# A change to a kernel

A Trainium2 kernel in raw Bass. Each change is traced through the code before it is run; then its result is given, and at the end why.

## The inputs

From the reference program:

~~~python
D_MODEL = 1024
BATCH = 1
SEQ = 1024
DEPTH = 1
DEC_BATCH = 8
DEC_SEQ = 8
PAST_LEN = 4096
PAGE_SIZE = 128
MIX_W = D_MODEL
POOL_W = MIX_W // 2
POOL_WINDOWS = (2, 4, 8, 16)
N_POOL_GROUPS = len(POOL_WINDOWS)
POOL_GROUP_W = POOL_W // N_POOL_GROUPS
POOL_HIST = max(POOL_WINDOWS) - 1
N_HEADS = 8
V_DIM = (MIX_W - POOL_W) // N_HEADS
NOPE_DIM = 64
ROPE_DIM = 32
Q_LORA = D_MODEL // 4
KV_LORA = D_MODEL // 4
IN_W = POOL_W + Q_LORA + KV_LORA + ROPE_DIM
D_FF = 4 * D_MODEL
N_MOD = 6
ROPE_BASE = 10000.0
EPS = 1e-6
Q_BLOCK = 128
SOFTMAX_SCALE = 1.0 / math.sqrt(NOPE_DIM + ROPE_DIM)
NEG_INF = -1e30
kernel_name = "hymba_pool_mla_adaln_decode_step"
_drawn_inputs = setup_inputs
def setup_inputs(seed: int = 0) -> dict:
    key = jax.random.key(seed)
    ks = jax.random.split(key, 32)
    f32 = jnp.float32
    n_pages = PAST_LEN // PAGE_SIZE
    n_used = DEC_BATCH * n_pages
    n_phys = n_used + n_used // 4
    nrm = lambda k, shape, s: jax.random.normal(k, shape, f32) * s
    page_table = jax.random.permutation(ks[0], n_phys)[:n_used].reshape(DEC_BATCH, n_pages).astype(jnp.int32)
    return {
        "x_prompt": nrm(ks[1], (BATCH, SEQ, D_MODEL), 1.0),
        "x_sample": nrm(ks[2], (DEC_BATCH, DEC_SEQ, D_MODEL), 1.0),
        "cache_latent": nrm(ks[3], (DEPTH, n_phys, PAGE_SIZE, KV_LORA), 1.0),
        "cache_krope": nrm(ks[4], (DEPTH, n_phys, PAGE_SIZE, ROPE_DIM), 1.0),
        "state_pool": nrm(ks[5], (DEPTH, DEC_BATCH, POOL_HIST, POOL_W), 1.0),
        "page_table": page_table,
        "c_prompt": nrm(ks[6], (BATCH, D_MODEL), 1.0),
        "c_sample": nrm(ks[7], (DEC_BATCH, D_MODEL), 1.0),
        "w_mod": nrm(ks[8], (DEPTH, D_MODEL, N_MOD * D_MODEL), 0.5 * D_MODEL ** -0.5),
        "b_mod": nrm(ks[9], (DEPTH, N_MOD * D_MODEL), 0.02),
        "g_mix": 1.0 + nrm(ks[10], (DEPTH, D_MODEL), 0.05),
        "w_in": nrm(ks[11], (DEPTH, D_MODEL, IN_W), D_MODEL ** -0.5),
        "g_q": 1.0 + nrm(ks[12], (DEPTH, Q_LORA), 0.05),
        "w_uq": nrm(ks[13], (DEPTH, Q_LORA, N_HEADS, NOPE_DIM + ROPE_DIM), Q_LORA ** -0.5),
        "g_kv": 1.0 + nrm(ks[14], (DEPTH, KV_LORA), 0.05),
        "w_uk": nrm(ks[15], (DEPTH, KV_LORA, N_HEADS, NOPE_DIM), KV_LORA ** -0.5),
        "w_uv": nrm(ks[16], (DEPTH, KV_LORA, N_HEADS, V_DIM), KV_LORA ** -0.5),
        "w_pool": nrm(ks[17], (DEPTH, N_POOL_GROUPS, POOL_GROUP_W, POOL_GROUP_W), POOL_GROUP_W ** -0.5),
        "pool_scale": 1.0 + nrm(ks[18], (DEPTH, POOL_W), 0.1),
        "w_out": nrm(ks[19], (DEPTH, MIX_W, D_MODEL), MIX_W ** -0.5),
        "g_mlp": 1.0 + nrm(ks[20], (DEPTH, D_MODEL), 0.05),
        "w_up": nrm(ks[21], (DEPTH, D_MODEL, D_FF), D_MODEL ** -0.5),
        "w_down": nrm(ks[22], (DEPTH, D_FF, D_MODEL), D_FF ** -0.5),
        "g_final": 1.0 + nrm(ks[23], (D_MODEL,), 0.05),
    }
def setup_inputs(seed=0):
    import zlib
    import numpy as np
    out = dict(_drawn_inputs(seed))
    spreads = {}
    factors = {'cache_latent': 8.0,
     'cache_krope': 8.0,
     'g_q': 8.0,
     'w_uk': 2.96,
     'pool_scale': 3.03,
     'g_mlp': 2.741}
    for name, (base, spread) in spreads.items():
        noise = np.random.default_rng([zlib.crc32(name.encode()), seed]).standard_normal(out[name].shape)
        drawn = base * np.exp(spread * noise) if base else spread * noise
        out[name] = __import__('jax').numpy.asarray(drawn.astype(out[name].dtype))
    for name, factor in factors.items():
        out[name] = (out[name] * factor).astype(out[name].dtype)
    return out
~~~

## The kernel

This version passes the check below. Parts that the changes do not touch are left out, as marked.

~~~python
from contextlib import ExitStack
import concourse.bass as bass
from concourse import mybir
F32 = mybir.dt.float32
F32R = mybir.dt.float32r
I32 = mybir.dt.int32
U32 = mybir.dt.uint32
ALU = mybir.AluOpType
ACT = mybir.ActivationFunctionType
AX_X = mybir.AxisListType.X
P = 128
D = 1024
KD = D // P
TP = 1024
PT = TP // P
NB, NS = 8, 8
TS = NB * NS
T = TP + TS
TT = PT + 1
H = 8
DN, DR, DV = 64, 32, 64
DQ = DN + DR
C = 256
CC = C // P
POOL = 512
NG = 4
WINDOWS = (2, 4, 8, 16)
HIST = 15
PADL = 16
# ... lines 30 to 32 left out
WT = C + C + DR
# ... lines 34 to 36 left out
BLOCKS = ((0, 384), (384, 384), (768, 320))
PL = TP - BLOCKS[2][0]
NV = 76
V_MIX, V_MLP, V_FIN, V_POOL = 48, 56, 64, 72
K_ID, K_MASK, K_NEW, K_COS, K_SIN, K_CNT, K_OFF, K_ALL = 0, 128, 256, 320, 608, 896, 960, 965
NT = H * PT
# ... lines 43 to 49 stand in the diff
BLK = 512
TILES = BLK // P
NPAIR = KEYS // (2 * BLK)
HALF = KEYS // 2
M_SH1, M_SC1, M_G1, M_SH2, M_SC2, M_G2 = (KD * j for j in range(6))
ORDER = (0, 2, 1)
# ... lines 56 to 78 left out
def tile_rows(t):
    return P if t < PT else TS
class Chain:
    def __init__(self, eng, sem):
        self.eng, self.sem, self.n = eng, sem, 0
# ... lines 84 to 87 left out
def build(nc, x_p, x_s, cache_lat, cache_kr, state, table, c_p, c_s, w_mod, b_mod, g_mix, w_in, g_q, w_uq,
# ... lines 89 to 93 left out
    def sem(name):
        if name not in sems:
            sems[name] = ctx.enter_context(nc.semaphore(name))
        return sems[name]
# ... lines 98 to 105 left out
    R0 = H0 + 2 * KD * T * 4
    END = 229368
    def at(name, shape, dt, offset):
        n = 4
        for s in shape[1:]:
            n *= s
        assert offset + n <= END, (name, offset + n - END)
        return nc.alloc_sbuf_tensor_at(name, list(shape), dt, offset=offset)
# ... lines 114 to 122 left out
    ident = sm("ident", [P, P])
    ident_r = sm("ident_r", [P, P], F32R)
    mask_r = sm("mask_r", [P, P], F32R)
    ones = sm("ones", [P, P])
    modT = sm("modT", [P, 48, 10])
    vecT = sm("vecT", [P, NV])
    A1_at = small[0]
    A1 = sm("A1", [P, KD, 9])
    A2_at = small[0]
    A2 = sm("A2", [P, KD, 9])
    eps = sm("eps", [P, 1])
# ... lines 134 to 154 left out
    xstage = at("xstage", [P, TT, D], F32, R0)
    cst = at("cst", [P, K_ALL], F32, R0 + 36864)
    crow = at("crow", [9, D], F32, R0 + 40960)
    vrow = at("vrow", [NV, P], F32, R0 + 45056)
    cT = at("cT", [P, KD, 9], F32, R0 + 45568)
    cE = at("cE", [P, KD, 9], F32, R0 + 46080)
    ptab = at("ptab", [P, NB], I32, R0 + 46592)
    pf = at("pf", [P, NB], F32, R0 + 46656)
    hist = at("hist", [NB * HIST, POOL], F32, R0 + 47104)
    t_s = at("t_s", [P, KD, TS], F32, R0 + 49152)
# ... lines 165 to 175 stand in the diff
    latT_lo = at("latT_lo", [P, CC, T], F32R, R0 + 8704)
    cqT_hi = at("cqT_hi", [P, CC, T], F32R, R0 + 17408)
    cqT_lo = at("cqT_lo", [P, CC, T], F32R, R0 + 26112)
    v_all = at("v_all", [P, PT, H * DV], F32, R0 + 17408)
    wg_hi = at("wg_hi", [P, 2, KD * P], F32R, R0 + 34816)
    wg_lo = at("wg_lo", [P, 2, KD * P], F32R, R0 + 43008)
    raw = at("raw", [P, 2, 2 * WT], F32, R0 + 51200)
    hist_p = at("hist_p", [HIST, POOL], F32, R0 + 51200)
    hist_s = at("hist_s", [TS, POOL], F32, R0 + 53248)
    ue_p = at("ue_p", [P, NG, PADL + TP], F32, X0)
    ue_s = at("ue_s", [P, NG, NB, HIST + NS], F32, X0 + 16640)
    wq_hi = at("wq_hi", [P, CC, H * DQ], F32R, R0 + 61440)
    wq_lo = at("wq_lo", [P, CC, H * DQ], F32R, R0 + 67584)
    pa = at("pa", [P, PADL + TP], F32, R0)
# ... lines 190 to 210 left out
    siluT = at("siluT", [P, KD, 32], F32, R0 + 59904)
# ... lines 212 to 265 left out
    def bank(i):
        return psa[:, 512 * i:512 * i + 512]
# ... lines 268 to 287 left out
    def mod_matmuls(pe, silu, w, out, chunks=range(KD)):
        for c in chunks:
            rows = slice(32 * (c % 4), 32 * (c % 4) + 32)
            mm = pe.matmul(out[rows, :], silu[:, c, :], w[:, c, :], start=(c < 4), stop=(c >= 4))
        return mm
    def mod_turn(pe, row, out):
        for m in range(4):
            mm = pe.matmul(out[:, 9 * m:9 * m + 9], row[:, m * P:m * P + P], pick[:, :], start=True, stop=True)
        return mm
# ... lines 297 to 299 left out
    def _(sp):
        sp.dma_start(cst[:, :], consts).then_inc(sem("consts"), 16)
        for k, (t0, t1) in enumerate(X_LOADS):
            if t0 < PT:
                sp.dma_start(xstage[:, t0:t1, :], x_p.rearrange("(t p) n -> p t n", p=P)[:, t0:t1, :]).then_inc(sem(f"xin{k}"), 16)
            else:
# ... lines 306 to 315 stand in the diff
            elif j == 8:
# ... lines 317 to 323 stand in the diff
              .then_inc(sem(f"tile_dma{k}"), 16)
        load_mod(0)
        load_mod(1)
        load_raw(0)
# ... lines 328 to 340 stand in the diff
        load_raw(4)
        load_raw(5)
        sp.wait_ge(sem("x_kept"), 16)
        sp.wait_ge(sem("h_ready"), 25)
        sp.dma_start(wq_raw[:, :, :], w_uq.rearrange("(k p) n -> p k n", p=P)).then_inc(sem("wq_in"), 16)
        for j in range(6, 10):
            load_raw(j)
        sp.dma_start(pool_s[:, 0:HIST - NS, :], state[:, NS:HIST, :]).then_inc(sem("stored"), 16)
        sp.wait_ge(sem("latents"), TT)
        sp.dma_start(lat_p.rearrange("(t p) c -> p t c", p=P), lat[:, 0:PT, :]).then_inc(sem("lat_out"), 16)
        sp.dma_start(lat_s, lat[0:TS, PT, :]).then_inc(sem("lat_out"), 16)
        sp.dma_start(kr_p.rearrange("(t p) c -> p t c", p=P), krot[:, 0:PT, :]).then_inc(sem("lat_out"), 16)
        sp.dma_start(kr_s, krot[0:TS, PT, :]).then_inc(sem("lat_out"), 16)
        for t in range(TT):
            sp.wait_ge(sem("q_rotated"), t + 1)
            sp.dma_start(q_scr[t, :tile_rows(t), :], qst[:tile_rows(t), t % 2, :]).then_inc(sem(f"tile_out{t % 2}"), 16)
# ... lines 357 to 373 left out
        for b in range(NB):
            sp.dma_start(pool_s[b, HIST - NS:HIST, :], hist_s[b * NS:b * NS + NS, :]).then_inc(sem("stored"), 16)
        sp.wait_ge(sem("stored"), 16 * (2 + NB))
        barrier(sp, 1)
        def mods_in(hh):
            sp.wait_ge(sem("mod_mm"), hh + 4)
# ... lines 380 to 388 left out
        sp.dma_start(qs[:, :], q_scr[PT, 0:TS, :]).then_inc(sem("s4_in"), 16)
# ... lines 390 to 423 left out
        for p in range(3):
            for j, t in enumerate(TILES_OF[p]):
                y = 3 * p + j
                sp.wait_ge(sem("left"), TT + y + 1)
                sp.wait_ge(sem("right"), TT + y + 1)
                dst = y_p[t * P:t * P + P, :] if t < PT else y_s
                sp.dma_start(dst, yst[:tile_rows(t), y % YSLOTS, :]).then_inc(sem(f"tile_dma{y % YSLOTS}"), 16)
        for y in range(TT - YSLOTS, TT):
            sp.wait_ge(sem(f"tile_dma{y % YSLOTS}"), stored(y))
    @block.gpsimd
    def _(g):
        chain = Chain(g, sem("pool_chain"))
        def split(hi, lo, src):
# ... lines 437 to 452 stand in the diff
        g.wait_ge(sem("tile_turned"), 2 * TT)
        g.wait_ge(sem("x_sq"), TT)
        for j in range(4):
            split_raw(j)
        g.wait_ge(sem("h_ready"), 25)
        g.wait_ge(sem("hist_turned"), 1)
# ... lines 459 to 461 left out
        split(wq_hi[:, :, :], wq_lo[:, :, :], wq_raw[:, :, :]).then_inc(sem("wq_split"), 1)
        for j in range(6, 10):
            split_raw(j)
        g.wait_ge(sem("u_ev"), NG)
        g.wait_ge(sem("d_raw"), 1)
        g.wait_ge(sem("split"), 10)
        sums = ((pc, pc_s), (pd, pd_s))
        src, src_s = ue_p[:, NG - 1, :], ue_s[:, NG - 1, :, :]
# ... lines 470 to 482 left out
        g.tensor_tensor(pc_s[:, :, HIST:], pc_s[:, :, HIST:], src_s[:, :, HIST:], ALU.subtract).then_inc(sem("split"), 1)
        def split_wuk(p):
# ... lines 485 to 487 left out
            split(wuk_hi[:, :, :], wuk_lo[:, :, :], wuk_raw[:, :, :]).then_inc(sem("wuk_split"), 1)
# ... lines 489 to 512 left out
        def raw_in(q):
            g.wait_ge(sem(f"w_in{q % 2}"), 16 * (q // 2 + 1))
            return wraw[:, q % 2, :]
        def split_wo(n):
# ... lines 517 to 521 left out
            split(hi, lo, raw_in(n)).then_inc(sem("w_split"), 1)
        def split_up(i, f):
# ... lines 524 to 530 left out
            split(hi, lo, raw_in(up_job(i, f))).then_inc(sem("w_split"), 1)
        def split_down(i, c):
            g.wait_ge(sem("unit_mm"), wo_unit_at(2, KD - 1) + 1 if i == 0 else down_unit_at(i - 1, 2, KD - 1) + 1)
            split(wd_hi[:, c, :], wd_lo[:, c, :], raw_in(down_job(i, c))).then_inc(sem("w_split"), 1)
# ... lines 535 to 550 left out
            for f in range(FG):
                split_up(i, f)
            for c in range(FG):
                split_down(i, c)
    @block.tensor
# ... lines 556 to 626 stand in the diff
                pe.wait_ge(sem("hist_ev"), 1)
            if m < 3:
                pe.wait_ge(sem("latents"), 7 + m)
            if m >= 2:
                pe.wait_ge(sem("u_ev"), m - 1)
# ... lines 632 to 640 left out
        def turn_latents(t):
# ... lines 642 to 649 left out
            pe.transpose(bank(4 + 3 * (t % 2))[0:DR, 0:n], krot[:n, t, :], ident[:n, :n]).then_inc(sem("turned"), 1)
# ... lines 651 to 663 left out
        pe.wait_ge(sem("latents"), TT)
# ... lines 665 to 676 left out
        def pool_map(g):
            if g == 0:
                pe.wait_ge(sem("split"), 10)
# ... lines 680 to 689 left out
        pe.wait_ge(sem("split"), 9)
# ... lines 691 to 705 left out
        def turn_q(hh, w):
# ... lines 707 to 711 left out
            elif w == 0:
                pe.wait_ge(sem("mod_ev"), 3 + hh)
# ... lines 714 to 782 left out
        def mods(hh, chunks):
            if chunks[0] == 0:
# ... lines 785 to 789 left out
                else:
                    pe.wait_ge(sem("mod_ev"), 4 + hh)
# ... lines 792 to 794 left out
            if chunks[-1] == KD - 1:
                mm.then_inc(sem("mod_mm"), 1)
        def mods_back(hh):
            pe.wait_ge(sem("mod_row"), hh + 5)
            mod_turn(pe, modrow2[:, :], bank(3)).then_inc(sem("mod_turned"), 1)
# ... lines 800 to 838 left out
        pe.transpose(bank(7)[0:64, 0:NS], mask_new[:, :], ident[0:NS, 0:NS]).then_inc(sem("mask_mm"), 1)
# ... lines 840 to 897 left out
        def turn_probs(b, j):
# ... lines 899 to 905 left out
            if j == NPAIR - 1:
# ... lines 907 to 910 left out
                pe.transpose(bank(7)[0:NS, 64:128], s_sb[0:64, b % 2, HALF:], ident[0:64, 0:64]).then_inc(sem("pn_mm"), 1)
# ... lines 912 to 976 left out
        def total(p):
# ... lines 978 to 981 left out
            pe.matmul(bank(7)[:, :N], ones[:, :], hsq[:, 0, c0:c0 + N], start=True, stop=True).then_inc(sem("n_total"), 1)
        def up_unit(i, f, p):
# ... lines 984 to 989 left out
            for c in range(KD):
                if i == 0 and f == 0:
                    pe.wait_ge(sem("h_ready"), 25 + KD * p + c + 1)
# ... lines 993 to 1015 left out
        def turn_half(p, j, half, out):
            t = TILES_OF[p][j]
            n = tile_rows(t)
            pe.wait_ge(sem("x_scaled"), KD * p + 4 * half + 4)
# ... lines 1020 to 1049 left out
        for i in range(GROUPS):
# ... lines 1051 to 1054 left out
            for p in range(3):
                for n in range(KD):
                    last = i == GROUPS - 1
                    down_unit(i, p, n)
                    if last and p >= 1 and n == 1:
                        pe.wait_ge(sem("right"), TT + 3 * (p - 1))
                        tile_totals(p - 1, bank(7))
                    if last and p >= 1 and n >= 2:
                        j, half = (n - 2) // 2, n % 2
                        if half:
                            pe.wait_ge(sem("left"), TT + 3 * (p - 1) + j + 1)
                        elif j == 0:
                            pe.wait_ge(sem("n_root"), 3 + p)
                        else:
                            pe.wait_ge(sem("right"), TT + 3 * (p - 1) + j)
# ... lines 1070 to 1074 left out
        pe.wait_ge(sem("right"), TT + 6)
# ... lines 1076 to 1078 left out
    def _(act):
        chain = Chain(act, sem("act_chain"))
        act.dma_start(crow[0:1, :], c_p).then_inc(sem("vec_in"), 16)
        act.dma_start(crow[1:9, :], c_s).then_inc(sem("vec_in"), 16)
        r = 0
        for vec, n in ((b_mod, 48), (g_mix, KD), (g_mlp, KD), (g_final, KD), (pool_scale, NG)):
            act.dma_start(vrow[r:r + n, :], vec).then_inc(sem("vec_in"), 16)
# ... lines 1086 to 1088 left out
                act.dma_start(ptab[q:q + 4 * PAGES - 3:4, :], table.rearrange("b g -> g b")).then_inc(sem("table_in"), 16)
        def x_in(t):
            n = tile_rows(t)
            act.wait_ge(sem(f"xin{X_LOAD_OF[t]}"), 16)
            if t >= 1:
                act.wait_ge(sem("x_sq"), t)
# ... lines 1095 to 1125 stand in the diff
        def token_squares(t):
            n = tile_rows(t)
            act.wait_ge(sem("tok_mm"), t + 1)
            for half in range(2):
                chain(act.activation(junk[:n, :], bank(2 * (t % 3) + half)[:n, 0:C], ACT.Square,
# ... lines 1131 to 1151 stand in the diff
                n = PL if b == 2 else N
                ev = act.activation(ue_p[:, m, PADL + c0:PADL + c0 + n], bank(U_BANKS[m][b])[:, 0:n], ACT.Copy)
            act.activation(up_new[:, m, :], bank(U_BANKS[m][2])[:, PL - HIST:PL], ACT.Copy)
            act.activation(us_new[:, m, :], bank(U_BANKS[m][2])[:, PL:PL + TS], ACT.Copy)
            ev = act.activation(ue_s[:, m, :, HIST:],
                                bank(U_BANKS[m][2])[:, PL:PL + TS].rearrange("p (b s) -> p b s", b=NB), ACT.Copy)
            ev.then_inc(sem("u_ev"), 1)
        def turned_hi(t):
            n = tile_rows(t)
            tok = slice(t * P, t * P + n)
            act.wait_ge(sem("turned"), t + 1)
            pack = bank(2 + t % 2).rearrange("p (k n) -> p k n", k=4)
            act.activation(cqT_hi[:, :, tok], pack[:, 0:2, 0:n], ACT.Copy)
            act.activation(latT_hi[:, :, tok], pack[:, 2:4, 0:n], ACT.Copy)
            kr_dst = krr[DN:DQ, tok] if t < PT else krn[DN:DQ, :]
            act.activation(kr_dst, bank(4 + 3 * (t % 2))[0:DR, 0:n], ACT.Copy).then_inc(sem("turned_hi"), 1)
        def pool_in_hi(g):
            if g == 3:
                act.wait_ge(sem("split"), 11)
# ... lines 1171 to 1195 left out
        act.wait_ge(sem("split"), 10)
        act.activation(hist_p[:, :], bank(4)[0:HIST, :], ACT.Copy).then_inc(sem("hist_new"), 1)
        pool_in_hi(3)
        for g in range(NG):
# ... lines 1200 to 1204 left out
            for b, (c0, N) in blocks():
                act.activation(cat[:, g, c0:c0 + N], bank(POOL_BANKS[g % 2][b])[:, 0:N], ACT.Copy,
                               scale=vecT[:, V_POOL + g:V_POOL + g + 1]).then_inc(sem("pool_ev"), 1)
        barrier(act, 1)
        def rope_hi(u):
            act.activation(kT_hi[DN:DQ, u, :], krr[DN:DQ, 0:TP], ACT.Copy).then_inc(sem("kr_hi"), 1)
        def q_hi(hh, w):
            act.wait_ge(sem("q_turned"), 2 * hh + w + 1)
            if hh >= 2:
                act.wait_ge(sem("s_mm"), PT * (hh - 1))
            act.activation(qT_hi[:, hh % 2, 512 * w:512 * w + 512], bank(3 if hh else 3 - w)[0:DQ, :], ACT.Copy, scale=SCALE)\
               .then_inc(sem("q_hi"), 1)
        def k_hi(m):
            p, w = m // 2, m % 2
            act.wait_ge(sem("k_mm"), m + 1)
            if p >= 2:
                act.wait_ge(sem("s_mm"), PT * (2 * p - 2))
            for u in range(2):
                act.activation(kT_hi[0:DN, (2 * p + u) % 4, 512 * w:512 * w + 512],
                               bank(3 if p else w)[u * DN:u * DN + DN, :], ACT.Copy).then_inc(sem("k_hi"), 1)
# ... lines 1225 to 1233 left out
        def out_lo(hh, w):
# ... lines 1235 to 1237 left out
            act.activation(o_lo[:, w, :], bank(2)[DV:P, :], ACT.Copy).then_inc(sem("o_lo_done"), 1)
        def exponentials(i):
# ... lines 1240 to 1244 left out
            act.activation(prob[:, i % 3, 0:n], psa[:, 2048 + 1024 * (i % 2):2048 + 1024 * (i % 2) + n], ACT.Exp,
                           bias=nmx[:, i % 4:i % 4 + 1], accum_out=den[:, i % 4:i % 4 + 1]).then_inc(sem("exp"), 1)
# ... lines 1247 to 1253 left out
        for i in range(NT):
# ... lines 1255 to 1265 left out
            if t == 7:
                act.wait_ge(sem("mod_mm"), hh + 5)
                act.activation(modrow2[:, :], bank(3), ACT.Copy).then_inc(sem("mod_row"), 1)
# ... lines 1269 to 1286 left out
        def keys_turned(n, h):
# ... lines 1288 to 1290 left out
            act.activation(kt[:, n % 2, h, 0, :], bank((4 * n + 2 * h) % 3), ACT.Copy).then_inc(sem("kt_a"), 1)
# ... lines 1292 to 1298 left out
        def probs_turned(b, j):
# ... lines 1300 to 1303 left out
            act.activation(pT[:, j % 2, :, :, :].rearrange("p t h q -> p (t h q)"), bank(5), ACT.Copy).then_inc(sem("p5_ev"), 1)
            if j == NPAIR - 1:
# ... lines 1306 to 1308 left out
                act.activation(pTn[:, :], bank(7)[0:NS, 64:128], ACT.Copy).then_inc(sem("pn_ev"), 1)
# ... lines 1310 to 1330 left out
        def cat_high(p):
            c0, N = BLOCKS[ORDER[p]]
            for c in range(KD):
                act.activation(hhi[:, c, c0:c0 + N], cat[:, c, c0:c0 + N], ACT.Copy).then_inc(sem("cat_hi"), 1)
# ... lines 1335 to 1347 left out
        def root(p):
# ... lines 1349 to 1352 left out
            act.activation(rr1[:, :N], bank(7)[:, :N], ACT.Sqrt, bias=eps[:, :], scale=1.0 / D).then_inc(sem("n_root"), 1)
        def norm_high(p):
            c0, N = BLOCKS[ORDER[p]]
            base = 25 + (0, 8, 17)[p]
            if ORDER[p] == 2:
                act.wait_ge(sem("n_t"), base + 1)
                act.activation(hhi[:, :, TP:T], cat[:, :, TP:T], ACT.Copy).then_inc(sem("n_hi"), 1)
# ... lines 1360 to 1385 left out
        def y_left(p, j, out):
# ... lines 1387 to 1392 left out
            act.activation(yst[:n, y % YSLOTS, 0:512], out[:n, :], ACT.Copy, scale=rr2[:n, 2 * y:2 * y + 1])\
               .then_inc(sem("left"), 1)
# ... lines 1395 to 1415 left out
    def _(v):
        chain = Chain(v, sem("dve_chain"))
        tt = v.tensor_tensor
        v.wait_ge(sem("consts"), 16)
        v.tensor_copy(ident[:, :], cst[:, K_ID:K_ID + P])
        v.tensor_copy(ident_r[:, :], cst[:, K_ID:K_ID + P])
# ... lines 1422 to 1427 stand in the diff
        def modulate(n0, src):
            rows = slice(n0, n0 + 4)
            return tt(modT[:, rows, 0:9], src[:, 0:36].rearrange("p (m n) -> p m n", m=4),
                      vecT[:, rows].unsqueeze(2).to_broadcast([P, 4, 9]), ALU.add)
        def scaled(A, m, g, rows=slice(0, KD)):
            k = len(range(KD)[rows])
            return v.scalar_tensor_tensor(out=A[:, rows, :], in0=modT[:, m + rows.start:m + rows.stop, 0:9], scalar=1.0,
                                          in1=vecT[:, g + rows.start:g + rows.stop].unsqueeze(2).to_broadcast([P, k, 9]),
                                          op0=ALU.add, op1=ALU.mult)
        def x_right(t):
# ... lines 1438 to 1456 stand in the diff
            chain(v.reciprocal(cE[:, :, :], cE[:, :, :]))
            tt(siluT[:, :, 0:9], cT[:, :, :], cE[:, :, :], ALU.mult)
            tt(silu_keep[:, :, :], cT[:, :, :], cE[:, :, :], ALU.mult).then_inc(sem("silu"), 1)
            v.wait_ge(sem("table_in"), 64)
            chain(v.tensor_copy(pf[:, :], ptab[:, :]))
            for j in range(5):
                v.tensor_scalar(idx[:, :, j], pf[:, :], 16.0 if j < 4 else 4.0, cst[:, K_OFF + j:K_OFF + j + 1],
                                ALU.mult, ALU.add)
        for t in range(TT):
# ... lines 1466 to 1501 stand in the diff
             .then_inc(sem("h_ready"), 1)
        def h_samples():
            sample_scale(v, chain, t_s[:, :, :], xT[:, :, TP:T], rrb[:, TP:T], A1, M_SH1).then_inc(sem("n_t"), 1)
            v.wait_ge(sem("n_hi"), 25)
            tt(hlo[:, :, TP:T], t_s[:, :, :], hhi[:, :, TP:T].bitcast(F32), ALU.subtract).then_inc(sem("h_ready"), 1)
        v.wait_ge(sem("rows_in"), 80)
        def rotate(out, x, cos, sin, t1, t2, shape):
            h = DR // 2
            tt(t1, x, cos.to_broadcast(shape) if shape else cos, ALU.mult)
            tt(t2[..., 0:h], x[..., h:], sin[..., 0:h].to_broadcast(shape[:-1] + [h]) if shape else sin[..., 0:h], ALU.mult)
            chain(tt(t2[..., h:], x[..., 0:h], sin[..., h:].to_broadcast(shape[:-1] + [h]) if shape else sin[..., h:],
                     ALU.mult))
            return tt(out, t1, t2, ALU.add)
        def latents(t):
            n = tile_rows(t)
            v.wait_ge(sem("tok_root"), t + 1)
            chain(v.reciprocal(rsq[:n, t, :], rsq[:n, t, :]))
            left, right = bank(2 * (t % 3)), bank(2 * (t % 3) + 1)
            v.scalar_tensor_tensor(out=cqn[:n, t, :], in0=left[:n, 0:C], scalar=rsq[:n, t, 0:1], in1=gq_b[:n, :],
                                   op0=ALU.mult, op1=ALU.mult)
            v.scalar_tensor_tensor(out=lat[:n, t, :], in0=right[:n, 0:C], scalar=rsq[:n, t, 1:2], in1=gkv_b[:n, :],
                                   op0=ALU.mult, op1=ALU.mult)
            rotate(krot[:n, t, :], right[:n, C:C + DR], rope[:n, 0, t, :], rope[:n, 1, t, :], kt1[:n, :], kt2[:n, :], None)\
                .then_inc(sem("latents"), 1)
# ... lines 1526 to 1537 stand in the diff
                        scale_x(b, k + 1)
                    h_low(b, k)
        def pool_raw(g):
            v.wait_ge(sem("u_ev"), g + 1)
            src, src_s = ue_p[:, g, :], ue_s[:, g, :, :]
            bufs = ((pa, pa_s), (pb, pb_s))
            have = src, src_s
            if g >= 1:
                v.wait_ge(sem("d_raw"), g)
            for k in range(g + 1):
# ... lines 1548 to 1550 left out
                tt(a[:, first:], have[0][:, first:], have[0][:, first - s:PADL + TP - s], ALU.add)
# ... lines 1552 to 1554 left out
            v.scalar_tensor_tensor(out=src[:, 2 * PADL:], in0=have[0][:, 2 * PADL:], scalar=w, in1=src[:, 2 * PADL:],
                                   op0=ALU.mult, op1=ALU.subtract)
            v.scalar_tensor_tensor(out=src_s[:, :, HIST:], in0=have[1][:, :, HIST:], scalar=w, in1=src_s[:, :, HIST:],
                                   op0=ALU.mult, op1=ALU.subtract)
            first = src[:, PADL:2 * PADL]
            chain(tt(edge[:, :], have[0][:, PADL:2 * PADL], cnt[:, g, :], ALU.mult))
            tt(first, edge[:, :], first, ALU.subtract).then_inc(sem("d_raw"), 1)
        def pool_in_lo(g):
            d, d_s = (ue_p[:, g, :], ue_s[:, g, :, :]) if g < 3 else (pc, pc_s)
            v.wait_ge(sem("d_hi"), g + 1)
            tt(d_lo[:, g, 0:TP], d[:, PADL:], d_hi[:, g, 0:TP].bitcast(F32), ALU.subtract)
# ... lines 1566 to 1573 stand in the diff
            n = tile_rows(t)
            tok = slice(t * P, t * P + n)
            v.wait_ge(sem("turned_hi"), t + 1)
            pack = bank(2 + t % 2).rearrange("p (k n) -> p k n", k=4)
            tt(cqT_lo[:, :, tok], pack[:, 0:2, 0:n], cqT_hi[:, :, tok].bitcast(F32), ALU.subtract)
# ... lines 1579 to 1583 left out
        for t in range(TT):
            n = tile_rows(t)
# ... lines 1586 to 1599 left out
        v.wait_ge(sem("split"), 10)
# ... lines 1601 to 1619 left out
        def k_lo(m):
            p, w = m // 2, m % 2
            for u in range(2):
                dst = (2 * p + u) % 4, slice(512 * w, 512 * w + 512)
                v.wait_ge(sem("k_hi"), 2 * m + u + 1)
                tt(kT_lo[0:DN, dst[0], dst[1]], bank(3 if p else w)[u * DN:u * DN + DN, :],
                   kT_hi[0:DN, dst[0], dst[1]].bitcast(F32), ALU.subtract).then_inc(sem("k_lo"), 1)
        def the_rest(i):
# ... lines 1628 to 1635 left out
            dst = pt0[:, 0:nb, t * P:t * P + P] if t < 4 else pt1[:, 4:4 + nb, (t - 4) * P:(t - 3) * P]
            v.tensor_copy(dst, bank(group % 2)[:, 0:nb * P].rearrange("p (k n) -> p k n", k=nb)).then_inc(sem("pt_v"), 1)
        def one_over_sum(i):
# ... lines 1639 to 1641 left out
            v.reciprocal(rden[:, i % 4:i % 4 + 1], den[:, i % 4:i % 4 + 1]).then_inc(sem("rden"), 1)
# ... lines 1643 to 1647 left out
        def mods_in(hh):
            v.wait_ge(sem("mod_turned"), hh + 5)
            modulate(16 + 4 * hh, bank(3)).then_inc(sem("mod_ev"), 1)
# ... lines 1651 to 1732 left out
        def maximum5(b):
# ... lines 1734 to 1739 left out
            v.tensor_scalar(nmx5[64:128, :], max5[0:64, :], -SCALE, 0.0, ALU.mult, ALU.add).then_inc(sem("s_max"), 1)
# ... lines 1741 to 1749 left out
        def normalise5(b):
# ... lines 1751 to 1753 left out
            v.tensor_scalar(o_b[:, :], bank(6)[:, 0:C], srd[:, :], 1.0, ALU.mult, ALU.mult).then_inc(sem("o_b"), 1)
# ... lines 1755 to 1781 left out
        def residual(u, p, n, m):
# ... lines 1783 to 1795 left out
            v.scalar_tensor_tensor(out=xT[:, n, c0:c0 + N], in0=out[:, 0:N], scalar=modT[:, n + m, 0:1],
                                   in1=xT[:, n, c0:c0 + N], op0=ALU.mult, op1=ALU.add).then_inc(sem("unit_ev"), 1)
# ... lines 1798 to 1804 left out
        def norm_low(p):
# ... lines 1806 to 1809 left out
            if ORDER[p] == 2:
                sample_scale(v, chain, cat[:, :, TP:T], xT[:, :, TP:T], rr1[:, PL:PL + TS], A2, M_SH2).then_inc(sem("n_t"), 1)
                N, base = PL, base + 1
            def scale_x(c):
                v.scalar_tensor_tensor(out=cat[:, c, c0:c0 + N], in0=xT[:, c, c0:c0 + N], scalar=A2[:, c, 0:1],
                                       in1=rr1[:, :N], op0=ALU.mult, op1=ALU.mult).then_inc(sem("n_t"), 1)
# ... lines 1816 to 1819 left out
            for c in range(KD):
# ... lines 1821 to 1823 left out
                v.scalar_tensor_tensor(out=hlo[:, c, c0:c0 + N], in0=cat[:, c, c0:c0 + N], scalar=modT[:, M_SH2 + c, 0:1],
                                       in1=hhi[:, c, c0:c0 + N].bitcast(F32), op0=ALU.add, op1=ALU.subtract)\
                 .then_inc(sem("h_ready"), 1)
# ... lines 1827 to 1847 left out
        def relu_low(i, k, f, p):
# ... lines 1849 to 1852 left out
            tt(out, out, g_relu[:, f, c0:c0 + N], ALU.mult).then_inc(sem("g_sq"), 1)
# ... lines 1854 to 1856 left out
        def add_final(p, n):
            c0, N = BLOCKS[ORDER[p]]
            v.wait_ge(sem("n_sq"), 3 + KD * p + n + 1)
            left = hsq[:, 0, c0:c0 + N] if n == 1 else acc2[:, c0:c0 + N]
            return tt(acc2[:, c0:c0 + N], left, hsq[:, n, c0:c0 + N], ALU.add)
        def tile_inverse(p):
            v.wait_ge(sem("n_root"), 3 + p + 1)
            if p == 1:
                v.reciprocal(rr2[:, 6:10], rr2[:, 6:10])
                v.reciprocal(rr2[0:TS, 10:12], rr2[0:TS, 10:12]).then_inc(sem("n_inv"), 1)
            else:
                v.reciprocal(rr2[:, 6 * p:6 * p + 6], rr2[:, 6 * p:6 * p + 6]).then_inc(sem("n_inv"), 1)
            v.wait_ge(sem("n_inv"), p + 1)
        def y_right(p, j, out):
# ... lines 1871 to 1874 left out
            v.tensor_scalar(yst[:n, y % YSLOTS, 512:], out[:n, :], rr2[:n, 2 * y:2 * y + 1], 1.0, ALU.mult, ALU.mult)\
             .then_inc(sem("right"), 1)
# ... lines 1877 to 1945 left out
~~~

## The check

Each version is built for the chip and then run in the instruction-level simulator with its race detector on. The run must end, and the outputs must be finite and agree with the reference within bounds. A version can fail by a data race, a semaphore race, a deadlock, NaN or inf, wrong values, a read of memory that it has not written, or a refusal by the build. The simulator fills memory that was never written with NaN and refuses most reads of bytes that still belong to an earlier tile. The race detector takes semaphore waits and drains, with what follows from them, as order. Queue order serves between TensorE's matmuls and transposes, except in the row-tile case below; on another engine it does not order a compute instruction's write after an earlier compute instruction's read, whatever the distance. It also counts as data races, when nothing orders them, two engines on one PSUM bank and 32-partition quadrant, reads included; two matmuls from different row tiles of one tiling mode into one bank and quadrant; and two Pool instructions in which different Q7 cores both read or both write the same 16 partitions, the cores being counted from each operand's start partition. A wait on an engine's compute instruction covers its earlier compute instructions. Most reads of SBUF or PSUM bytes last written under another tensor's name are refused, padding included.

## Change 1, to the kernel above

~~~diff
--- before.py
+++ after.py
@@ -43,7 +43,11 @@
 X_LOADS = ((0, 1), (1, 2), (2, 4), (4, 6), (6, 8), (8, 9))
 X_LOAD_OF = (0, 1, 2, 2, 3, 3, 4, 4, 5)
 MOD_ORDER = (2, 0, 3, 1)
-PIECES = ((0, 0), (0, 4), 'L0', (1, 0), 'L1', (1, 4), (2, 0), 'L2', (2, 4), 'L3', 'S', 'L4', 'L5', 'L6', 'L7', 'L8')
+PIECES = ('M0', 'M1', (0, 0), (1, 0), (2, 0), 'M2', 'M3', (0, 4), (1, 4), 'L0', 'L1', 'L2', (2, 4), 'S', 'L3', 'L4', 'L5', 'H',
+          'L6', 'L7', 'L8')
+MOD_BANKS = (0, 1, 6, 7)
+H_ORDER = [(p[0], c) for p in PIECES if not isinstance(p, str) for c in range(p[1], p[1] + 4)]
+H_AT = [[H_ORDER.index((b, c)) + 1 for c in range(KD)] for b in range(3)]
 U_BANKS = ((6, 7, 0), (1, 2, 3), (4, 5, 6), (7, 0, 1))
 POOL_BANKS = ((4, 5, 6), (7, 0, 1))
 KEYS = PAGES * P
@@ -165,11 +169,12 @@
     wm = [at(f"wm{k}", [P, KD, 512], F32, H0 + (0, 34816, 17408, 52224)[k]) for k in range(4)]
     th = at("th", [P, 6, 384], F32, R0 + 61440)
     rrb = at("rrb", [P, T], F32, R0 + 70656)
-    x_junk = at("x_junk", [P, D], F32, R0 + 77312)
+    raw_more = at("raw_more", [P, 2, 2 * WT], F32, R0 + 77312)
+    x_junk = at("x_junk", [P, D], F32, R0 + 61440)
     modrow = at("modrow", [P, 2, 512], F32, R0 + 86528)
-    r_diag = at("r_diag", [P, 2, P], F32, R0 + 90624)
-    x_ssq = at("x_ssq", [P, TT], F32, R0 + 91648)
-    x_rs = at("x_rs", [P, TT], F32, R0 + 91712)
+    r_diag = at("r_diag", [P, 2, 3, P], F32, R0 + 90624)
+    x_ssq = at("x_ssq", [P, TT], F32, R0 + 93696)
+    x_rs = at("x_rs", [P, TT], F32, R0 + 93760)
     wv_hi = at("wv_hi", [P, KD, WT], F32R, R0)
     wv_lo = at("wv_lo", [P, KD, WT], F32R, R0 + 17408)
     latT_hi = at("latT_hi", [P, CC, T], F32R, R0)
@@ -306,10 +311,11 @@
                 sp.dma_start(xstage[:TS, t0, :], x_s).then_inc(sem(f"xin{k}"), 16)
         w_in3 = w_in.rearrange("(k p) n -> p k n", p=P)
         def load_raw(j):
-            if j >= 2:
-                sp.wait_ge(sem("split"), j - 1)
+            if j >= 4:
+                sp.wait_ge(sem("split"), j - 1 - 2 * (j < 6))
             if j < 4:
-                dst, src = raw[:, j % 2, :].rearrange("p (k n) -> p k n", k=2), w_in3[:, 2 * j:2 * j + 2, POOL:]
+                dst = (raw, raw_more)[j // 2][:, j % 2, :].rearrange("p (k n) -> p k n", k=2)
+                src = w_in3[:, 2 * j:2 * j + 2, POOL:]
             elif j < 8:
                 dst = raw[:, j % 2, 0:KD * P].rearrange("p (k n) -> p k n", k=KD)
                 src = w_in3[:, :, (j - 4) * P:(j - 3) * P]
@@ -317,7 +323,7 @@
                 dst, src = raw[:, 0, 0:CC * H * DV].rearrange("p (k n) -> p k n", k=CC), w_uv.rearrange("(k p) n -> p k n", p=P)
             else:
                 dst, src = raw[:, 1, 0:NG * P].rearrange("p (g n) -> p g n", g=NG), w_pool.rearrange("g i o -> i g o")
-            sp.dma_start(dst, src).then_inc(sem(f"raw_in{j % 2}"), 16)
+            sp.dma_start(dst, src).then_inc(sem(f"raw_in{j}") if j < 4 else sem(f"raw_in{j % 2}"), 16)
         w_mod3 = w_mod.rearrange("(k p) n -> p k n", p=P)
         def load_mod(k):
             sp.dma_start(wm[k][:, :, :], w_mod3[:, :, MOD_ORDER[k] * 512:MOD_ORDER[k] * 512 + 512])\
@@ -328,13 +334,13 @@
         load_raw(1)
         load_mod(2)
         load_mod(3)
+        load_raw(2)
+        load_raw(3)
         sp.dma_start(gq_b[:, :], g_q.partition_broadcast(P)).then_inc(sem("rows_in"), 16)
         sp.dma_start(gkv_b[:, :], g_kv.partition_broadcast(P)).then_inc(sem("rows_in"), 16)
         sp.dma_start(rope[:, :, :, :].rearrange("p a t r -> p (a t r)"), consts[:, K_COS:K_CNT]).then_inc(sem("rows_in"), 16)
         sp.dma_start(cnt[:, :, :].rearrange("p g t -> p (g t)"), consts[:, K_CNT:K_OFF]).then_inc(sem("rows_in"), 16)
         sp.dma_start(hist[:, :], state.rearrange("b t n -> (b t) n")).then_inc(sem("rows_in"), 16)
-        load_raw(2)
-        load_raw(3)
         sp.wait_ge(sem("left"), TT)
         sp.wait_ge(sem("right"), TT)
         sp.dma_start(x_scr, xT[:, :, :].rearrange("p k t -> p (k t)")).then_inc(sem("x_kept"), 16)
@@ -437,16 +443,18 @@
             chain(g.tensor_scalar(hi, src, 1.0, 0.0, ALU.mult, ALU.add))
             return g.tensor_tensor(lo, src, hi.bitcast(F32), ALU.subtract)
         def split_raw(j):
-            g.wait_ge(sem(f"raw_in{j % 2}"), 16 * (j // 2 + 1))
             if j < 4:
-                src = raw[:, j % 2, :].rearrange("p (k n) -> p k n", k=2)
+                g.wait_ge(sem(f"raw_in{j}"), 16)
+                src = (raw, raw_more)[j // 2][:, j % 2, :].rearrange("p (k n) -> p k n", k=2)
                 hi, lo = wv_hi[:, 2 * j:2 * j + 2, :], wv_lo[:, 2 * j:2 * j + 2, :]
             elif j < 9:
+                g.wait_ge(sem(f"raw_in{j % 2}"), 16 * (j // 2))
                 if j >= 6:
                     g.wait_ge(sem("u_mm"), 3 * (j - 5))
                 n = KD * P if j < 8 else CC * H * DV
                 src, hi, lo = raw[:, j % 2, 0:n], wg_hi[:, j % 2, 0:n], wg_lo[:, j % 2, 0:n]
             else:
+                g.wait_ge(sem(f"raw_in{j % 2}"), 16 * (j // 2))
                 g.wait_ge(sem("u_mm"), 12)
                 src, hi, lo = raw[:, 1, 0:NG * P], wg_hi[:, 1, 0:NG * P], wg_lo[:, 1, 0:NG * P]
             split(hi, lo, src).then_inc(sem("split"), 1)
@@ -556,71 +564,92 @@
     def _(pe):
         def columns():
             pe.wait_ge(sem("vec_in"), 16 * 7)
-            pe.transpose(bank(5)[:, 0:NV], vrow[:, :], ident[0:NV, 0:NV])
+            pe.transpose(bank(7)[:, 0:NV], vrow[:, :], ident[0:NV, 0:NV])
             for c in range(KD):
-                mm = pe.transpose(bank(5)[:, P + 9 * c:P + 9 * c + 9], crow[:, c * P:c * P + P], ident[0:9, 0:9])
+                mm = pe.transpose(bank(7)[:, P + 9 * c:P + 9 * c + 9], crow[:, c * P:c * P + P], ident[0:9, 0:9])
             mm.then_inc(sem("vec_turned"), 1)
-        def row_scale(t):
-            n = tile_rows(t)
-            pe.wait_ge(sem("r_diag"), t + 1)
-            if t >= 2:
-                pe.wait_ge(sem("r_kept"), t - 1)
-            pe.matmul(bank(6 + t % 2)[:, 0:n], ones[:n, :], r_diag[:n, t % 2, :n], start=True, stop=True)\
-              .then_inc(sem("r_mm"), 1)
+        def row_scales(b):
+            pe.wait_ge(sem("r_diag"), b + 1)
+            if b == 1:
+                pe.wait_ge(sem("c_copied"), 1)
+            if b == 2:
+                pe.wait_ge(sem("r_kept"), 1)
+            for j in range(3):
+                n = tile_rows(3 * b + j)
+                mm = pe.matmul(bank(6 + b % 2)[:, j * P:j * P + n], ones[:n, :], r_diag[:n, b % 2, j, :n], start=True, stop=True)
+            mm.then_inc(sem("r_mm"), 1)
         def modulations(k):
             if k == 0:
                 pe.wait_ge(sem("silu"), 1)
             pe.wait_ge(sem(f"tile_dma{k}"), 16)
-            if k >= 2:
-                pe.wait_ge(sem("mod_ev"), k - 1)
-            mod_matmuls(pe, siluT, wm[k], bank(4 + k % 2)).then_inc(sem("mod_mm"), 1)
+            if k < 2:
+                pe.wait_ge(sem("left"), TT - 2)
+                pe.wait_ge(sem("right"), TT - 2)
+            else:
+                pe.wait_ge(sem("r_kept"), 5 - k)
+            mod_matmuls(pe, siluT, wm[k], bank(MOD_BANKS[k])).then_inc(sem("mod_mm"), 1)
         def mods_turned(k):
             pe.wait_ge(sem("mod_row"), k + 1)
-            mod_turn(pe, modrow[:, k % 2, :], bank(4 + k % 2)).then_inc(sem("mod_turned"), 1)
+            mod_turn(pe, modrow[:, k % 2, :], bank(MOD_BANKS[k])).then_inc(sem("mod_turned"), 1)
         pe.wait_ge(sem("cst_ready"), 1)
         for t in range(TT):
             n = tile_rows(t)
             pe.wait_ge(sem(f"xin{X_LOAD_OF[t]}"), 16)
-            if t >= 2:
-                pe.wait_ge(sem("left"), t - 1)
-                pe.wait_ge(sem("right"), t - 1)
+            if t >= 3:
+                pe.wait_ge(sem("left"), t - 2)
+                pe.wait_ge(sem("right"), t - 2)
             for half in range(2):
                 for c in range(4):
                     f = 4 * half + c
-                    mm = pe.transpose(bank(2 * (t % 2) + half)[:, c * P:c * P + n],
+                    mm = pe.transpose(bank(2 * (t % 3) + half)[:, c * P:c * P + n],
                                       xstage[:n, t, f * P:f * P + P], ident[:n, :n])
                 mm.then_inc(sem("tile_turned"), 1)
             if t == 1:
                 columns()
-            if t >= 2:
-                row_scale(t - 2)
-        for t in range(TT - 2, TT):
-            row_scale(t)
-        for k in range(4):
-            modulations(k)
-            mods_turned(k)
-        pe.wait_ge(sem("rows_in"), 80)
-        pe.wait_ge(sem("r_kept"), TT)
-        for g in range(NG):
-            mm = pe.transpose(bank(7)[:, NB * HIST * g:NB * HIST * (g + 1)], hist[:, g * P:g * P + P],
-                              ident[0:NB * HIST, 0:NB * HIST])
-        mm.then_inc(sem("hist_turned"), 1)
-        for t in range(TT):
+            if t in (5, 8):
+                row_scales(t // 3 - 1)
+        modulations(0)
+        row_scales(2)
+        modulations(1)
+        mods_turned(0)
+        mods_turned(1)
+        def project(t, chunks):
             n = tile_rows(t)
-            if t >= 3:
-                pe.wait_ge(sem("latents"), t - 2)
-            if t == PT:
-                pe.wait_ge(sem("h_ready"), 25)
-            for c in range(KD):
-                if t % 3 == 0:
-                    pe.wait_ge(sem("h_ready"), 8 * (t // 3) + c + 1)
+            for c in chunks:
+                if t % 3 == 0 or c < 4:
+                    pe.wait_ge(sem("h_ready"), H_AT[t // 3][c])
                 if t == 0 and c % 2 == 0:
                     pe.wait_ge(sem("split"), c // 2 + 1)
                 for q, (x, w) in enumerate(products(hhi, hlo, wv_hi, wv_lo)):
                     for half, (w0, w1) in enumerate(((0, C), (C, WT))):
                         mm = pe.matmul(bank(2 * (t % 3) + half)[:n, 0:w1 - w0], x[:, c, t * P:t * P + n],
                                        w[:, c, w0:w1], start=(c == 0 and q == 0), stop=(c == KD - 1 and q == 2))
-            mm.then_inc(sem("tok_mm"), 1)
+            if c == KD - 1:
+                mm.then_inc(sem("tok_mm"), 1)
+        def block_zero(chunks):
+            for c in chunks:
+                for t in range(3):
+                    project(t, (c,))
+        pe.wait_ge(sem("mod_ev"), 2)
+        block_zero(range(3))
+        modulations(2)
+        modulations(3)
+        mods_turned(2)
+        mods_turned(3)
+        block_zero(range(3, 4))
+        for t in range(3):
+            project(t, range(4, KD))
+        pe.wait_ge(sem("rows_in"), 80)
+        pe.wait_ge(sem("mod_ev"), 4)
+        for g in range(NG):
+            mm = pe.transpose(bank(7)[:, NB * HIST * g:NB * HIST * (g + 1)], hist[:, g * P:g * P + P],
+                              ident[0:NB * HIST, 0:NB * HIST])
+        mm.then_inc(sem("hist_turned"), 1)
+        for t in range(3, TT):
+            pe.wait_ge(sem("latents"), t - 2)
+            if t == PT:
+                pe.wait_ge(sem("h_ready"), 25)
+            project(t, range(KD))
         for m in range(NG):
             pe.wait_ge(sem("split"), 5 + m)
             if m == 0:
@@ -1095,31 +1124,29 @@
             act.activation(x_junk[:n, :], xstage[:n, t, :], ACT.Square, accum_out=x_ssq[:n, t:t + 1]).then_inc(sem("x_sq"), 1)
             act.wait_ge(sem("tile_turned"), 2 * t + 1)
             act.activation(xT[:, 0:4, t * P:t * P + n],
-                           bank(2 * (t % 2)).rearrange("p (k n) -> p k n", k=4)[:, :, 0:n], ACT.Copy)\
+                           bank(2 * (t % 3)).rearrange("p (k n) -> p k n", k=4)[:, :, 0:n], ACT.Copy)\
                .then_inc(sem("left"), 1)
-        def x_root(t):
-            n = tile_rows(t)
-            act.wait_ge(sem("x_sq"), t + 1)
-            act.activation(x_rs[:n, t:t + 1], x_ssq[:n, t:t + 1], ACT.Sqrt, bias=eps[:n, :], scale=1.0 / D)\
+        def x_roots(b):
+            act.wait_ge(sem("x_sq"), 3 * b + 3)
+            act.activation(x_rs[:, 3 * b:3 * b + 3], x_ssq[:, 3 * b:3 * b + 3], ACT.Sqrt, bias=eps[:, :], scale=1.0 / D)\
                .then_inc(sem("x_root"), 1)
+        def mod_rows(k):
+            act.wait_ge(sem("mod_mm"), k + 1)
+            if k >= 2:
+                act.wait_ge(sem("mod_turned"), k - 1)
+            act.activation(modrow[:, k % 2, :], bank(MOD_BANKS[k]), ACT.Copy).then_inc(sem("mod_row"), 1)
+        act.wait_ge(sem("cst_ready"), 1)
         x_in(0)
         x_in(1)
         act.wait_ge(sem("c_copied"), 1)
         act.activation(cE[:, :, :], cT[:, :, :], ACT.Exp, scale=-1.0).then_inc(sem("c_exp"), 1)
-        act.wait_ge(sem("cst_ready"), 1)
-        x_root(0)
-        x_root(1)
         for t in range(2, TT):
             x_in(t)
-            x_root(t)
-        for k in range(4):
-            act.wait_ge(sem("mod_mm"), k + 1)
-            if k >= 2:
-                act.wait_ge(sem("mod_turned"), k - 1)
-            act.activation(modrow[:, k % 2, :], bank(4 + k % 2), ACT.Copy).then_inc(sem("mod_row"), 1)
+            if t % 3 == 2:
+                x_roots(t // 3)
         def h_high(b, c):
             c0, N = BLOCKS[b]
-            n, k = PL if b == 2 else N, KD * b + c
+            n, k = PL if b == 2 else N, H_AT[b][c] - 1
             act.wait_ge(sem("n_t"), k + 1)
             act.activation(hhi[:, c, c0:c0 + n], th[:, k % 6, :n], ACT.Identity, bias=modT[:, M_SH1 + c, 0:1])\
                .then_inc(sem("n_hi"), 1)
@@ -1131,21 +1158,26 @@
                                      accum_out=ssq[:n, t, half:half + 1]))
             act.activation(rsq[:n, t, :], ssq[:n, t, :], ACT.Sqrt, bias=eps[:n, :], scale=1.0 / C)\
                .then_inc(sem("tok_root"), 1)
+        def history_in():
+            act.wait_ge(sem("hist_turned"), 1)
+            act.wait_ge(sem("x_kept"), 16)
+            act.wait_ge(sem("h_ready"), 25)
+            act.activation(ue_s[:, :, :, 0:HIST],
+                           bank(7)[:, 0:NG * NB * HIST].rearrange("p (g b t) -> p g b t", g=NG, b=NB), ACT.Copy)\
+               .then_inc(sem("hist_ev"), 1)
         for piece in PIECES:
             if piece[0] == 'L':
                 token_squares(int(piece[1]))
+            elif piece[0] == 'M':
+                mod_rows(int(piece[1]))
+            elif piece == 'H':
+                history_in()
             elif piece == 'S':
                 act.wait_ge(sem("n_t"), 25)
                 act.activation(hhi[:, :, TP:T], t_s[:, :, :], ACT.Copy).then_inc(sem("n_hi"), 1)
             else:
                 for c in range(piece[1], piece[1] + 4):
                     h_high(piece[0], c)
-        act.wait_ge(sem("hist_turned"), 1)
-        act.wait_ge(sem("x_kept"), 16)
-        act.wait_ge(sem("h_ready"), 25)
-        act.activation(ue_s[:, :, :, 0:HIST],
-                       bank(7)[:, 0:NG * NB * HIST].rearrange("p (g b t) -> p g b t", g=NG, b=NB), ACT.Copy)\
-           .then_inc(sem("hist_ev"), 1)
         for m in range(NG):
             act.wait_ge(sem("u_mm"), 3 * (m + 1))
             for b, (c0, N) in blocks():
@@ -1422,6 +1454,7 @@
         v.tensor_copy(mask_r[:, :], cst[:, K_MASK:K_MASK + P])
         v.tensor_copy(mask_new[:, :], cst[0:NS, K_NEW:K_NEW + 64])
         v.memset(eps[:, :], EPS)
+        v.memset(x_ssq[:, TT - 1:TT], 0.0)
         chain(v.memset(siluT[:, :, :], 0.0))
         v.reduce_sum(pick[:, :], cst[:, K_ID:K_ID + P].rearrange("p (a n) -> p n a", a=4)[:, 0:9, :], axis=AX_X)
         v.memset(ones[:, :], 1.0).then_inc(sem("cst_ready"), 1)
@@ -1438,19 +1471,19 @@
             n = tile_rows(t)
             v.wait_ge(sem("tile_turned"), 2 * t + 2)
             v.tensor_copy(xT[:, 4:8, t * P:t * P + n],
-                          bank(2 * (t % 2) + 1).rearrange("p (k n) -> p k n", k=4)[:, :, 0:n]).then_inc(sem("right"), 1)
-        def diagonal(t):
-            n = tile_rows(t)
-            v.wait_ge(sem("x_root"), t + 1)
-            chain(v.reciprocal(x_rs[:n, t:t + 1], x_rs[:n, t:t + 1]))
-            if t >= 2:
-                v.wait_ge(sem("r_mm"), t - 1)
-            v.tensor_scalar(r_diag[:n, t % 2, :n], ident[:n, :n], x_rs[:n, t:t + 1], 1.0, ALU.mult, ALU.mult)\
-             .then_inc(sem("r_diag"), 1)
-        def keep_scale(t):
-            n = tile_rows(t)
-            v.wait_ge(sem("r_mm"), t + 1)
-            v.tensor_copy(rrb[:, t * P:t * P + n], bank(6 + t % 2)[:, 0:n]).then_inc(sem("r_kept"), 1)
+                          bank(2 * (t % 3) + 1).rearrange("p (k n) -> p k n", k=4)[:, :, 0:n]).then_inc(sem("right"), 1)
+        def diagonals(b):
+            v.wait_ge(sem("x_root"), b + 1)
+            chain(v.reciprocal(x_rs[:, 3 * b:3 * b + 3], x_rs[:, 3 * b:3 * b + 3]))
+            if b == 2:
+                v.wait_ge(sem("r_mm"), 1)
+            for j in range(3):
+                mm = v.tensor_scalar(r_diag[:, b % 2, j, :], ident[:, :], x_rs[:, 3 * b + j:3 * b + j + 1], 1.0, ALU.mult, ALU.mult)
+            mm.then_inc(sem("r_diag"), 1)
+        def keep_scales(b):
+            c0, N = BLOCKS[b]
+            v.wait_ge(sem("r_mm"), b + 1)
+            v.tensor_copy(rrb[:, c0:c0 + N], bank(6 + b % 2)[:, 0:N]).then_inc(sem("r_kept"), 1)
         def silu_and_pages():
             v.wait_ge(sem("c_exp"), 1)
             chain(v.tensor_scalar_add(cE[:, :, :], cE[:, :, :], 1.0))
@@ -1466,36 +1499,31 @@
             x_right(t)
             if t == 1:
                 v.wait_ge(sem("vec_turned"), 1)
-                v.tensor_copy(vecT[:, :], bank(5)[:, 0:NV])
-                v.tensor_copy(cT[:, :, :], bank(5)[:, P:P + KD * 9].rearrange("p (k n) -> p k n", k=KD))\
+                v.tensor_copy(vecT[:, :], bank(7)[:, 0:NV])
+                v.tensor_copy(cT[:, :, :], bank(7)[:, P:P + KD * 9].rearrange("p (k n) -> p k n", k=KD))\
                  .then_inc(sem("c_copied"), 1)
-            if t >= 2:
-                diagonal(t - 2)
             if t == 3:
                 silu_and_pages()
-            if t >= 3:
-                keep_scale(t - 3)
-        diagonal(TT - 2)
-        keep_scale(TT - 3)
-        diagonal(TT - 1)
-        keep_scale(TT - 2)
-        keep_scale(TT - 1)
+            if t in (4, 7):
+                diagonals(t // 3 - 1)
+            if t in (6, 8):
+                keep_scales(t // 2 - 3)
+        diagonals(2)
+        keep_scales(2)
         def mod_in(k):
             v.wait_ge(sem("mod_turned"), k + 1)
-            modulate(4 * MOD_ORDER[k], bank(4 + k % 2)).then_inc(sem("mod_ev"), 1)
-        def mods_half(half):
-            mod_in(2 * half)
-            v.wait_ge(sem("mod_ev"), 2 * half + 1)
-            chain(scaled(A1, M_SC1, V_MIX, slice(4 * half, 4 * half + 4)))
-            mod_in(2 * half + 1)
+            modulate(4 * MOD_ORDER[k], bank(MOD_BANKS[k])).then_inc(sem("mod_ev"), 1)
+            if k % 2 == 0:
+                v.wait_ge(sem("mod_ev"), k + 1)
+                chain(scaled(A1, M_SC1, V_MIX, slice(2 * k, 2 * k + 4)))
         def scale_x(b, c):
             c0, N = BLOCKS[b]
-            n, k = PL if b == 2 else N, KD * b + c
+            n, k = PL if b == 2 else N, H_AT[b][c] - 1
             v.scalar_tensor_tensor(out=th[:, k % 6, :n], in0=xT[:, c, c0:c0 + n], scalar=A1[:, c, 0:1],
                                    in1=rrb[:, c0:c0 + n], op0=ALU.mult, op1=ALU.mult).then_inc(sem("n_t"), 1)
         def h_low(b, c):
             c0, N = BLOCKS[b]
-            n, k = PL if b == 2 else N, KD * b + c
+            n, k = PL if b == 2 else N, H_AT[b][c] - 1
             v.wait_ge(sem("n_hi"), k + 1)
             v.scalar_tensor_tensor(out=hlo[:, c, c0:c0 + n], in0=th[:, k % 6, :n], scalar=modT[:, M_SH1 + c, 0:1],
                                    in1=hhi[:, c, c0:c0 + n].bitcast(F32), op0=ALU.add, op1=ALU.subtract)\
@@ -1526,12 +1554,16 @@
         for piece in PIECES:
             if piece[0] == 'L':
                 latents(int(piece[1]))
+            elif piece[0] == 'M':
+                mod_in(int(piece[1]))
             elif piece == 'S':
                 h_samples()
+            elif piece == 'H':
+                v.wait_ge(sem("x_kept"), 16)
+                v.wait_ge(sem("h_ready"), 25)
+                chain(v.memset(ue_p[:, :, 0:PADL], 0.0))
             else:
                 b, c = piece
-                if b == 0:
-                    mods_half(c // 4)
                 scale_x(b, c)
                 for k in range(c, c + 4):
                     if k + 1 < c + 4:
@@ -1566,8 +1598,6 @@
             tt(d_lo[:, g, TP:T].rearrange("p (b s) -> p b s", b=NB), d_s[:, :, HIST:],
                d_hi[:, g, TP:T].bitcast(F32).rearrange("p (b s) -> p b s", b=NB), ALU.subtract)\
                 .then_inc(sem("d_lo"), 1)
-        v.wait_ge(sem("x_kept"), 16)
-        chain(v.memset(ue_p[:, :, 0:PADL], 0.0))
         for g in range(3):
             pool_raw(g)
         def turned_lo(t):
~~~

### Trace

1. The hunks, in order.
   - PIECES gains M0–M3 and H. MOD_BANKS = (0, 1, 6, 7), and H_ORDER/H_AT number the h pieces.
   - `raw_more` is at R0+77312 and `x_junk` moves to R0+61440. `r_diag` grows, and `x_ssq`/`x_rs` shift.
   - `load_raw`/`split_raw`: j<4 get four buffers and semaphores raw_in0..3. The row loads move after load_raw(3).
   - PE: x transposes rotate over banks 0–5, `columns` uses bank 7, `row_scales` banks 6/7, modulations MOD_BANKS. `project` is split by chunk, with modulations 2 and 3 in the middle.
   - ACT: `x_roots` by threes, `mod_rows`, and `history_in` before L6. The cst_ready wait moves first.
   - DVE: memset of x_ssq column 8, `diagonals`, `keep_scales`, `mod_in` with the A1 halves, and the ue_p memset moved to H.

2. Numbering. H_ORDER is (0,0–3), (1,0–3), (2,0–3), (0,4–7), (1,4–7), (2,4–7). So H_AT[0] = 1..4, 13..16; H_AT[1] = 5..8, 17..20; H_AT[2] = 9..12, 21..24. DVE and ACT walk the same PIECES, so n_t, n_hi and h_ready rise in that order, and S takes 25, as `act.wait_ge(sem("n_t"), 25)` expects.

3. Does the `th` ring of six still hold? Slot k%6 is rewritten by `scale_x` at k+6, after `h_low` k on the same engine. In (1,0) the order is s4 s5 h4 s6. h4 waits n_hi 5, which ACT gives after n_t 5, the completion of s4, and that covers h0–h3. s6 and s7 (slots 0, 1) are therefore ordered. In (2,0), s10 follows h8, which covers h4–h7. The L pieces that no longer intervene were not needed.

4. Do h writes run into `wm`? wm is 16384 bytes and a chunk of hhi 4352 bytes. Taking R0 = H0 + 2·34816 as hhi then hlo, wm0/wm1 lie under chunks 0–3 of hhi/hlo and wm2/wm3 under chunks 4–7. (0,0), (1,0), (2,0) touch only chunks 0–3, after M1, hence after mod_turned 2 and both matmul sets. Chunks 4–7 begin after M3 (mod_turned 4). S writes all chunks later still.

5. Banks at the start. Transpose t≥3 waits left and right t−2, which frees the banks of tile t−3. `columns` fills bank 7, and row_scales(1) waits c_copied. row_scales(2) on bank 6 waits r_kept 1. modulations 0 and 1 wait left/right 7, so tile 6 has left banks 0 and 1. k=2 (bank 6) waits r_kept 3 and k=3 (bank 7) waits r_kept 2, the last keepers there.

6. Does `block_zero` open banks 2–5 while tiles 7 and 8 are still read? It waits mod_ev 2. That DVE instruction follows every `x_right`, and depends through mod_turned on mod_row, which ACT issues after every `x_in`. It also ends the reads of banks 0 and 1. Open groups in banks 0–5 are interrupted only by starts in banks 6 and 7. The Trainium skill says `first_mm` clears bits only in its own bank and quadrants, so partial sums survive. The three groups in one row_scales bank each finish in one matmul at disjoint columns.

7. Later banks. The history transposes into bank 7 wait mod_ev 4. u m=0 uses banks 6, 7, 0: bank 6 is free by mod_ev 4, 7 by hist_ev, 0 by latents 7. t=3..8 wait latents t−2 for their banks.

8. Deadlock at the early stage? row_scales(0) follows t=5 and needs diagonals(0), issued at DVE t=4 with x_root 1 after x_in(2). keep_scales(0) at DVE t=6 needs only row_scales(0). keep_scales(1) at t=8 follows x_right(8), and PE issues row_scales(1) after the t=8 transposes. keep_scales(2) needs row_scales(2), behind modulations(0), which needs silu (DVE t=3) and left/right 7. None circles.

9. Deadlock later? PE reaches modulations(2) after h_ready 3 and split 2. DVE reaches M2 after (2,0), needing only ACT. ACT M2 waits mod_turned 1, M3 mod_turned 2. Then mod_turned 4 releases (0,4), and PE takes chunk 3 and chunks 4–7 with h_ready 13–16. L0 follows (1,4), when PE has completed t=0. L2 precedes (2,4), which t=6 needs, and PE passes t=2 without it. H waits on hist_turned, issued before t=3, on x_kept, which hangs on left/right TT, and on h_ready 25 from S. No later piece is needed by any of these.

10. `project` waits: t=1, 2 at c≥4 carry none, yet t=0's chunks 4–7 ran first on PE with h_ready up to 16. t=4, 5 and 7 follow t=3 and 6. t=8 waits 25. wv chunks are guarded by split c//2+1 at t=0, up to 4.

11. Raw loads. load_raw(4) waits split 1 and load_raw(5) split 2, the last readers of raw slots 0 and 1; j=6 waits split 5. raw_in0 goes 16, 32, 48, 64 and the waits for j=4, 6, 8 are 32, 48, 64; raw_in1 matches for 5, 7, 9. Each later increment is issued only after the split that waited on the earlier value, so no wait is ambiguous.

12. SP formerly passed split 4 before the wq_raw load and now passes only split 2. Could that load hit `raw_more`, whatever its hidden offset? It also waits h_ready 25. S follows L2 on DVE; L2 needs tok_mm, so PE passed split 4. That orders Pool's reads of raw_more first.

13. Bytes. raw_more ends at R0+86016, below modrow at 86528. r_diag takes 2·3·128·4 = 3072 bytes and ends at 93696, where x_ssq starts. x_junk (61440–65536) lies under th, written only after mod_ev 1, hence after ACT's x_in. siluT ends at 60928. The region names in lines 134–154 and 190–210 are left out, as is H0, so the total cannot be formed; the printed growth is 2048 bytes.

14. Unwritten data. x_roots(2) reads rows 64–127 of column 8. `v.memset(x_ssq[:, TT - 1:TT], 0.0)` writes them before cst_ready, for which ACT now waits before x_in(0). Their root is sqrt(EPS), finite when inverted, and row_scales reads only r_diag[:64] for tile 8.

15. DVE's H memset and ACT's ue_s writes enter xT's area. Both wait x_kept and h_ready 25, so the saving DMA and the last xT reads are over. In `scaled`, k=0 and k=2 select A1 rows 0:4 and 4:8. MOD_ORDER supplies scale then shift for each half, and h_high's n_t wait covers mod_in.

16. Every suspicion closes on printed lines. The riskiest new access is the h write over wm0/wm1 while modulations 2 and 3 are outstanding; the chunk ranges and `v.wait_ge(sem("mod_turned"), k + 1)` close it. What is left is hidden placement around raw_more. The forecast is a pass.

Verdict before the run: it passes the check (chance of passing: 83 in 100).

### Result

The version passed the check. It also gave the right result on a Trainium2 chip.

## Why change 1 passed

A near version deadlocked:

~~~text
DeadlockException: Deadlock detected!
simulate(): machine quiescent with 7 timeline(s) still parked — deadlock:
  Core 0: PE is stuck at I-1398 (EventSemaphore, just before kernel.py:627): r_kept (Sem176) is 3 and must be >= 9. Everything found on this core that adds to it has run; DVE I-13350 (TensorCopy, kernel.py:1488) is the last in program order.
  Core 0: ACT is stuck at I-11661 (EventSemaphore, just before kernel.py:1139): mod_mm (Sem134) is 2 and must be >= 3. PE I-1472 (Matmult, kernel.py:296) would add 1, but comes 65 instructions after I-1398, where PE is stuck; 9 more instructions would add to it.
[cut]
~~~

From that version to this one:

~~~diff
--- before.py
+++ after.py
@@ -614,6 +614,4 @@
         mods_turned(0)
         mods_turned(1)
-        pe.wait_ge(sem("rows_in"), 80)
-        pe.wait_ge(sem("r_kept"), TT)
         def project(t, chunks):
             n = tile_rows(t)
~~~

The place that could most easily have broken is the count on `r_kept`. Before the change, `keep_scale(t)` added 1 for each of nine tiles. Now `keep_scales(b)` adds 1 for each of three blocks, so the semaphore ends at 3. A wait can be met only if enough increments are issued; the code decides that.

The near version still had `pe.wait_ge(sem("r_kept"), TT)` after `mods_turned(1)`, and TT is 9. The message shows it: `r_kept` is 3, must be >= 9, and everything found that adds to it has run. PE therefore never issues the third modulation, and ACT stays at `mod_mm` 2 of 3.

The passing version drops that line. Its remaining waits on `r_kept` ask for 1 in `row_scales(2)`, and for 3 and 2 in `modulations(2)` and `modulations(3)` through `5 - k`. All are reachable.

The old line also kept the history transposes off bank 7 until its readers were done. `pe.wait_ge(sem("mod_ev"), 4)` now does this: it follows DVE's last modulation read of bank 7, and `modulations(3)` had already waited for the block-1 scale copy out of that bank. The near version's other removed wait, `rows_in` at 80, stands again before the history transposes.

The trace in hindsight. The forecast was right. Steps 5 and 8 decided it: the three `keep_scales` calls meet `r_kept` waits of 1, 3 and 2, and none circles. Step 7 closed bank 7 with `mod_ev` 4. Step 1 never lists the removed `r_kept` wait at TT, so the trace does not say that the nine increments became three. Step 4 assumed R0 = H0 + 2·34816, which the printed R0, T and KD bear out, with `hhi` then `hlo` in that space, which no printed line shows; step 12 left the offset of `wq_raw` open, and step 15 takes from left-out lines that `ue_p` and `ue_s` lie over xT. Step 16's "Every suspicion closes on printed lines" therefore says too much. The passing check settles those placements for the simulator, and the correct chip run shows no harm from them.

To carry over. When a per-tile step becomes a per-block step, recount the semaphore's total and check every wait on it, then name what now guards the PSUM bank that the removed wait protected.
